# A change to a kernel

A Trainium2 kernel in raw Bass. Each change is traced through the code before it is run; then its result is given, and at the end why.

## The inputs

From the reference program:

~~~python
D_MODEL = 1024
BATCH = 1
SEQ = 128
DEPTH = 2
DEC_BATCH = 1
DEC_SEQ = 256
PAST_LEN = 128
GRID_W = 64
EPS = 1e-6
N_MOD = 6
POOL_GROUPS = 4
POOL_WINDOWS = (2, 4, 8, 16)
POOL_DIM = D_MODEL // 2
POOL_GROUP_DIM = POOL_DIM // POOL_GROUPS
ATT_HEADS = 4
ATT_QK_DIM = 64
ATT_V_DIM = 2 * ATT_QK_DIM
ATT_QK_TOTAL = ATT_HEADS * 2 * ATT_QK_DIM
ATT_DIM = ATT_HEADS * ATT_V_DIM
ROPE_BASE = 10000.0
Q_BLOCK = 128
SSD_DIM = D_MODEL // 2
SSD_HEAD_DIM = 64
SSD_HEADS = SSD_DIM // SSD_HEAD_DIM
SSD_GROUPS = 2
SSD_STATE = 128
SSD_CONV_W = 3
SSD_CHUNK = 128
SSD_XBC_DIM = SSD_DIM + 2 * SSD_GROUPS * SSD_STATE
MIX_DIM = POOL_DIM + ATT_DIM + SSD_DIM
IN_SIZES = (POOL_DIM, ATT_QK_TOTAL, ATT_QK_TOTAL, ATT_DIM, SSD_DIM, SSD_XBC_DIM, 2 * SSD_HEADS)
IN_DIM = sum(IN_SIZES)
FFN_DIM = ((8 * D_MODEL // 3 + 127) // 128) * 128
FFN_CONV_W = 3
kernel_name = 'hybrid_flow_prefix_trunk'
~~~

The reference program's inputs, by name, type and shape:

~~~text
x_prompt: float32 [1, 128, 1024]
x_sample: float32 [1, 256, 1024]
c: float32 [1, 1024]
cache_attn_k: float32 [1, 2, 128, 4, 2, 64]
cache_attn_v: float32 [1, 2, 128, 4, 128]
state_ssd: float32 [1, 2, 2, 8, 64, 128]
c_ctx: float32 [1024]
w_mod: float32 [2, 1024, 6144]
b_mod: float32 [2, 6144]
norm1_g: float32 [2, 1024]
w_in: float32 [2, 1024, 3600]
pool_w: float32 [2, 4, 128, 128]
pool_scale: float32 [2, 512]
att_lambda: float32 [2, 4, 64]
att_subln_g: float32 [2, 128]
ssd_conv_w: float32 [2, 3, 1024]
ssd_conv_b: float32 [2, 1024]
ssd_dt_bias: float32 [2, 2, 8]
ssd_A_log: float32 [2, 2, 8]
ssd_D: float32 [2, 8]
ssd_norm_g: float32 [2, 512]
w_gate: float32 [2, 1024, 3072]
b_gate: float32 [2, 3072]
w_branch: float32 [2, 1536, 1024]
w_out: float32 [2, 1024, 1024]
norm2_g: float32 [2, 1024]
ffn_w_up: float32 [2, 1024, 5632]
ffn_conv_w: float32 [2, 3, 5632]
ffn_conv_b: float32 [2, 5632]
ffn_w_down: float32 [2, 2816, 1024]
final_norm_g: float32 [1024]
~~~

## The kernel

This version passes the check below. Parts that the changes do not touch are left out, as marked.

~~~python
from contextlib import ExitStack
import numpy as np
import concourse.bass as bass
from concourse import mybir
F32 = mybir.dt.float32
F32R = mybir.dt.float32r
ALU = mybir.AluOpType
ACT = mybir.ActivationFunctionType
AX = mybir.AxisListType
P = 128
D = 1024
KT = D // P
DEPTH = 2
SEQ, LAT, PAST = 128, 256, 128
GRID_W = 64
EPS = 1e-6
GAP = 2
CTX0 = LAT + GAP
T = CTX0 + SEQ
# ... lines 20 to 22 left out
HEADS = 4
QK = 64
# ... lines 25 to 27 left out
PADL = 8
# ... lines 29 to 31 left out
FT = FFN // P
NEG = -1e30
XBC, UU, QQ, KK, VV, ZZ, GATE, BRANCH, OUT, UP, DOWN = (
# ... lines 35 to 41 left out
BANKS = 4
LN_EXP = "natural_log_exp_and_others"
DOWN_CUTS = ((0, 8), (8, 15), (15, FT))
UNITS = ([(XBC, j, 0) for j in range(8)] + [(UU, j, 0) for j in range(4)] + [(QQ, j, 0) for j in range(4)]
# ... lines 46 to 49 left out
NU = len(UNITS)
U_OF = {u: i for i, u in enumerate(UNITS)}
AHEAD = 3
NRAW, NMOD, NHL = 4, 2, 3
JOINT = 3
MODT = 6 * KT
MOD_HEAD = 2 * KT
# ... lines 57 to 60 left out
G2_LAST = UP0 + G2_EVERY * (MODT - MOD_G2) - 1
HEAD_LAST = DOWN0 + MOD_HEAD + 1
PREP = HEAD_LAST + 1
POOL_LO = range(AHEAD, AHEAD + 8)
MIX0 = U_OF[(ZZ, 0, 0)]
def closing_unit(g):
# ... lines 67 to 74 stand in the diff
        return [G_OF[(VV, c)] for c in range(NCH)] if part == 3 else []
    if kind == BRANCH:
        return [G_OF[(BRANCH, j)], G_OF[(BRANCH, j + 1)]]
    if kind == DOWN:
        return [G_OF[(DOWN, j)]] if part == 2 else []
# ... lines 80 to 104 left out
PAR = {}
_at = 0
for _name, _n in (("n2g", KT), ("pscale", 4), ("subg", 1), ("li", 1), ("oml", 1),
                  ("cw", 24), ("cb", 8), ("ssdg", 4), ("ssdD", 4), ("bgate", 24), ("fw", 6 * FT), ("fb", 2 * FT),
                  ("dtb", 16), ("alog", 16), ("lam", 4 * QK), ("wdt", KT * 16), ("plw", 4 * P)):
    PAR[_name] = (_at, _n)
    _at += _n
NPAR = _at
# ... lines 113 to 123 stand in the diff
NCONV = 8 + 2 * FT
M_DT, M_DTT, M_SM, M_PW, M_ATT, M_SSD, M_N2 = 1, 2, 3, 4, 8, 12, 14
S_TASKS = ((0, 0), (1, 1), (2, 0), (2, 1))
# ... lines 127 to 134 left out
def count(l, per, i):
    return l * per + i + 1
class Steps:
    def __init__(self, eng, sem):
        self.eng, self.sem, self.n = eng, sem, 0
    def then(self, ins):
        ins.then_inc(self.sem, 1)
        self.n += 1
        self.eng.wait_ge(self.sem, self.n)
def tables():
    t = np.zeros((P, NTAB), np.float32)
    def put(name, a):
        at, n = TAB[name]
        t[:, at:at + n] = a
# ... lines 149 to 158 left out
    half = QK // 2
# ... lines 160 to 169 left out
    edge = np.zeros((4, 2, PADL), np.float32)
    for g, w in enumerate(WINDOWS):
        h = w // 2
        for k in range(PADL):
            edge[g, 0, k] = 1.0 / (min(k, h) + h)
            tail = PADL - k
# ... lines 176 to 181 stand in the diff
    with ctx:
        def sb(name, shape, dt=F32, where=ctx):
            return where.enter_context(nc.sbuf_tensor(name, shape, dt))
        def sem(name):
            return ctx.enter_context(nc.semaphore(name))
        raw = sb("raw", [P, NRAW, P * KT])
        rawm = sb("rawm", [P, NMOD, P * KT])
        wh = sb("wh", [P, NHL, P * KT], F32R)
        wl = sb("wl", [P, NHL, P * KT], F32R)
        x = sb("x", [P, KT, T])
        hh = sb("hh", [P, KT, T], F32R)
        hl = sb("hl", [P, KT, T], F32R)
# ... lines 194 to 208 left out
        with ExitStack() as a:
            head = sb("head", [P, MOD_HEAD, P * KT], where=a)
        sb("main_region", [P, 24 * T + 8 * T + 4 * T + 4 * UW + HEADS * T])
        with ExitStack() as a:
            qt = sb("qt", [P, HEADS, T], where=a)
            kt_ = sb("kt", [P, HEADS, PAST + T], where=a)
            vv = sb("vv", [P, 4, 4 * P], where=a)
            pr = sb("pr", [P, 2, 2, PAST + LAT], where=a)
            at_ = sb("at", [P, 2, PAST + LAT], where=a)
        with ExitStack() as a:
            xt = sb("xt", [P, NCH, 4 * P], where=a)
            bg = sb("bg", [P, NCH, 4 * P], where=a)
            hst = sb("hst", [P, 4, 4 * P], where=a)
            xw = sb("xw", [P, 4 * P], where=a)
            with ExitStack() as b:
                rst = sb("rst", [P, 4, T], where=b)
            ee = sb("ee", [P, 2, 4 * P], where=a)
# ... lines 226 to 232 stand in the diff
            ml = sb("ml", [P, KT, T], F32R, where=a)
        sb("mixer_region", [P, 2 * HEADS * T + HEADS * PAST + 16 * P + 6 * (PAST + LAT)])
        cv = sb("cv", [P, 2, T])
        th = sb("th", [P, 2, T])
        sqa = sb("sqa", [P, T])
        rs = sb("rs", [P, T])
        prm = sb("prm", [P, NPAR])
        tb = sb("tb", [P, NTAB])
        wdh = sb("wdh", [P, KT * 16], F32R)
        wdl = sb("wdl", [P, KT * 16], F32R)
        mod = sb("mod", [P, MODT, 2])
        macc = sb("macc", [P, MODT, 2])
# ... lines 245 to 247 left out
        cs = sb("cs", [P, 2 * KT])
        csh = sb("csh", [P, 2 * KT])
        cst = sb("cst", [P, 2 * KT])
# ... lines 251 to 269 left out
        bm = sb("bm", [P, NBIAS])
        acc = [ctx.enter_context(nc.psum_tensor(f"acc{i}", [P, 512], F32)) for i in range(BANKS)]
        misc = ctx.enter_context(nc.psum_tensor("misc", [P, 512], F32))
        mix5 = ctx.enter_context(nc.psum_tensor("mix5", [P, 512], F32))
        mix6 = ctx.enter_context(nc.psum_tensor("mix6", [P, 512], F32))
        mix7 = ctx.enter_context(nc.psum_tensor("mix7", [P, 512], F32))
# ... lines 276 to 282 stand in the diff
            return prm[:, at:at + n]
        def tab_(name):
            at, n = TAB[name]
            return tb[:, at:at + n]
        ident, ones, le, ge, gt, lt = (tab_(n) for n in ("ident", "ones", "le", "ge", "gt", "lt"))
        tri, neg = (le, ge), (tab_("negf"), tab_("negb"))
        cos, sin = tab_("cos"), tab_("sin")
        edge = tab_("edge").rearrange("p (g s k) -> p g s k", g=4, s=2)
# ... lines 291 to 296 stand in the diff
        fg_in = sem("fg_in")
        par_in = sem("par_in")
        cache_in = sem("cache_in")
# ... lines 300 to 302 left out
        hi_done = sem("hi_done")
        lo_done = sem("lo_done")
        pool_lo_done = sem("pool_lo_done")
# ... lines 306 to 310 left out
        cs_ready = sem("cs_ready")
        cs_tanh = sem("cs_tanh")
        cs_half = sem("cs_half")
        mod_read = sem("mod_read")
        misc_done = sem("misc_done")
        att_ss = sem("att_ss")
        z_ss = sem("z_ss")
        zeroed = sem("zeroed")
        sq_done = sem("sq_done")
        sq_sum = sem("sq_sum")
        rs_ready = sem("rs_ready")
        h_full = sem("h_full")
        h_hi = sem("h_hi")
        h_lo = sem("h_lo")
# ... lines 325 to 385 left out
        SP_N1, SP_OP, SP_OT, SP_Z, SP_MG, SP_N2, SP_FF = 0, 8, 12, 16, 20, 28, 36
        NSPLIT = SP_FF + FT
# ... lines 388 to 393 left out
        def wait_lo(eng, n):
            on_pool, number = lo_number(n)
            eng.wait_ge(pool_lo_done if on_pool else lo_done, number)
        def group_done(eng, l, g):
            eng.wait_ge(unit_used, count(l, NU, closing_unit(g)))
# ... lines 399 to 404 left out
        def misc_read(eng, l, i):
            if i == 0 or i == M_N2:
                eng.wait_ge(rs_ready, count(l, 2, i == M_N2))
# ... lines 408 to 415 left out
            elif i < M_SSD:
                eng.wait_ge(att_ss, count(l, HEADS, i - M_ATT))
            else:
                eng.wait_ge(z_ss, count(l, 2, i - M_SSD))
        block = ctx.enter_context(nc.Block())
        @block.sync
# ... lines 422 to 439 stand in the diff
                    sp.dma_start(raw[:, raw_slot(u), 0:COLS[u]], wstream[i, :, 0:COLS[u]]) \
                        .then_inc(raw_in[raw_slot(u)], 16)
                else:
                    n = MOD_NO[l, u]
                    if n >= NMOD:
                        sp.wait_ge(mod_used, n - NMOD + 1)
                    sp.dma_start(rawm[:, n % NMOD, :], wstream[i, :, :]).then_inc(mod_in[n % NMOD], 16)
        @block.gpsimd
        def _(pool):
# ... lines 449 to 454 stand in the diff
                    if j == 0:
                        if not first:
# ... lines 457 to 473 stand in the diff
                    pool.wait_ge(hi_done, count(l, NU, u))
                    s, n = (l * NU + u) % NHL, COLS[u]
                    nc.gpsimd.tensor_tensor(wl[:, s, 0:n], raw[:, raw_slot(u), 0:n], wh[:, s, 0:n].bitcast(F32),
                                            ALU.subtract).then_inc(pool_lo_done, 1)
# ... lines 478 to 484 stand in the diff
                nc.gpsimd.memset(ot[:, :, LAT:CTX0], 0.0).then_inc(pads, 1)
                pool.wait_ge(pads, l + 1)
                tmp = [gates[:, 20:22, :].rearrange("p a t -> p (a t)")[:, 0:UW],
                       gates[:, 22:24, :].rearrange("p a t -> p (a t)")[:, 0:UW]]
                for j in range(4):
                    pool.wait_ge(u_in, count(l, 4, j))
                    step.then(nc.gpsimd.tensor_tensor(tmp[0][:, 1:UW], ut[:, j, 0:UW - 1], ut[:, j, 1:UW], ALU.add))
                    lo, cur = 1, 0
# ... lines 493 to 501 left out
                    for (a, b), u0 in zip(SEGS, (ULAT, UCTX)):
# ... lines 503 to 507 left out
                        ins = nc.gpsimd.tensor_tensor(out[:, a:b], out[:, a:b], ut[:, j, u0:u0 + n], ALU.subtract)
# ... lines 509 to 512 left out
                pool.wait_ge(qk_done, count(l, 2 * HEADS, 2 * HEADS - 1))
                pool.dma_start(newk[l], kt_[:, :, PAST + CTX0:PAST + T]).then_inc(k_out, 16)
                pool.wait_ge(v_in, count(l, NCH, NCH - 1))
                pool.dma_start(newv[l], vv[:, 3, :]).then_inc(v_out, 16)
# ... lines 517 to 524 left out
                for j in range(KT):
                    pool.wait_ge(gb_done, count(l, 24, KT + j))
                    nc.gpsimd.tensor_tensor(gates[:, j, :], gates[:, j, :], gates[:, KT + j, :], ALU.add).then_inc(mg_done, 1)
                sum_squares(l, False, KT * (2 * l + 1))
                group_done(pool, l, G_OF[(OUT, KT - 1)])
                pool.dma_start(crow[:, :, :], cvec_rows).then_inc(crow_in, 16)
                if l + 1 < DEPTH:
                    pool.wait_ge(h_full, count(l, NFULL, NFULL - 1))
                    load_params(l + 1)
                for j in range(KT):
                    pool.wait_ge(sq_done, KT * (2 * l + 2) + j + 1)
                    if j == 0:
# ... lines 537 to 543 stand in the diff
                pool.dma_start(y[:, j, :], gates[:, j, :]).then_inc(y_out, 16)
            pool.wait_ge(y_out, 16 * KT)
            pool.wait_ge(st_out, 32 * DEPTH)
            pool.wait_ge(k_out, 16 * DEPTH)
            pool.wait_ge(v_out, 16 * DEPTH)
        @block.tensor
        def _(pe):
# ... lines 551 to 568 stand in the diff
                elif l:
                    misc_read(pe, l - 1, NMISC - 1)
            def three(out, sh, sl, mhi, mlo, start, stop):
                mm(out, sh, mhi, start=start, stop=False)
                mm(out, sh, mlo, start=False, stop=False)
                return mm(out, sl, mhi, start=False, stop=stop)
            def unit(l, u):
                kind, j, part = UNITS[u]
                s = (l * NU + u) % NHL
                wait_lo(pe, l * NU + u)
# ... lines 579 to 584 left out
                if kind == VV:
                    for kk in range(2):
                        k = 2 * part + kk
                        for c in range(NCH):
                            g = G_OF[(VV, c)]
                            bank = open_bank(g) if k == 0 else acc[g % BANKS]
# ... lines 591 to 594 left out
                elif kind == BRANCH:
                    b = j // KT
                    src = ((hh, hl, 0), (hh, hl, 4), (osh, osl, 0))[b]
                    for jj in range(2):
                        g = G_OF[(BRANCH, j + jj)]
                        bank = open_bank(g)
                        for k in range(4):
                            if jj == 0 and j % KT == 0:
                                pe.wait_ge(h_lo, count(l, NSPLIT, (SP_OP, SP_OT, SP_Z)[b] + k))
# ... lines 604 to 606 left out
                elif kind == DOWN:
                    g = G_OF[(DOWN, j)]
                    k0, k1 = DOWN_CUTS[part]
                    bank = open_bank(g) if part == 0 else acc[g % BANKS]
                    for k in range(k0, k1):
                        if j == 0:
                            pe.wait_ge(h_lo, count(l, NSPLIT, SP_FF + k))
                        w1, w2 = blk(k - k0)
                        last = three(bank[:, 0:T], w1, w2, ah[:, k, :], al[:, k, :], k == 0, k == FT - 1)
                else:
                    g = G_OF[(kind, j)]
                    bank = open_bank(g)
                    first = SP_MG if (kind, j) == (OUT, 0) else None
                    srch, srcl = (mh, ml) if kind == OUT else (hh, hl)
                    for k in range(KT):
                        if first is not None:
                            pe.wait_ge(h_lo, count(l, NSPLIT, first + k))
# ... lines 624 to 626 left out
            def joint(l, u0, split0):
                kind = UNITS[u0][0]
                banks = []
                for i in range(JOINT):
                    wait_lo(pe, l * NU + u0 + i)
# ... lines 632 to 634 left out
                    banks.append(acc[g % BANKS])
                def product(i, k):
                    s = (l * NU + u0 + i) % NHL
# ... lines 638 to 645 stand in the diff
                pe.wait_ge(h_lo, count(l, NSPLIT, split0 + KT - 1))
                for i in range(JOINT):
                    product(i, KT - 2)
                    product(i, KT - 1).then_inc(unit_used, 1)
            def time_steps(l):
# ... lines 651 to 655 left out
                last.then_inc(misc_done, 1)
            def time_transposes(l):
# ... lines 658 to 661 left out
                last.then_inc(misc_done, 1)
            def cumulative(l):
# ... lines 664 to 669 left out
                mm(mz[:, 4 * n:6 * n], ones, adt[:, :], start=True, stop=True).then_inc(misc_done, 1)
            def scores(l, i):
                h, t = divmod(i, NCH)
                nk, k0 = (PAST + LAT, 0) if t < 2 else (SEQ, PAST + CTX0)
                if t == 0:
                    pe.wait_ge(qk_done, count(l, 2 * HEADS, 2 * h + 1))
# ... lines 676 to 679 left out
                for m_, bank in enumerate((mix5, mix6)):
                    q = slice(QK * m_, QK * m_ + QK)
                    last = mm(bank[:, 0:nk], qt[q, h, CHUNK0[t]:CHUNK0[t] + P], kt_[q, h, k0:k0 + nk],
                              start=True, stop=True)
                last.then_inc(s_done, 1)
            def transposes(l, i):
                n = 3 if i % NCH < 2 else 1
                pe.wait_ge(a_done, count(l, NATT, i))
# ... lines 688 to 694 stand in the diff
            def values(l, i):
                h, t = divmod(i, NCH)
                if i == 0:
# ... lines 698 to 765 left out
            def mixers(l, s):
# ... lines 767 to 778 left out
                if SLOT_PW <= s < SLOT_PW + 4:
# ... lines 780 to 782 left out
                    mm(mz, prm_("plw", P * j, P), gates[:, 16 + j, :], start=True, stop=True).then_inc(misc_done, 1)
# ... lines 784 to 787 left out
                if SLOT_X <= s < SLOT_X + HEADS:
# ... lines 789 to 791 left out
                    mm(mz, ones, rst[:, h, :], start=True, stop=True).then_inc(misc_done, 1)
# ... lines 793 to 798 left out
                if SLOT_RMS <= s < SLOT_RMS + 2:
                    g = s - SLOT_RMS
                    misc_turn(l, M_SSD + g)
                    pe.wait_ge(zsq_done, l + 1)
# ... lines 803 to 810 stand in the diff
                for u in range(NU):
                    if u in (0, UP0):
                        if u:
                            mean_squares(l, M_N2, 2 * l + 1)
                        joint(l, u, SP_N2 if u else SP_N1)
                    elif u not in (1, 2, UP0 + 1, UP0 + 2):
                        unit(l, u)
# ... lines 818 to 824 stand in the diff
            af = nc.scalar.activation
            step = Steps(act, act_step)
            eps = tab_("eps")
            def hi(l, u):
                act.wait_ge(raw_in[raw_slot(u)], raw_value(l, u))
                if l * NU + u >= NHL:
                    act.wait_ge(unit_used, l * NU + u - NHL + 1)
                s, n = (l * NU + u) % NHL, COLS[u]
                af(wh[:, s, 0:n], raw[:, raw_slot(u), 0:n], ACT.Copy).then_inc(hi_done, 1)
            def inv_rms(l, i, n):
                act.wait_ge(misc_done, count(l, NMISC, i))
                if i:
                    act.wait_ge(h_full, count(l, NFULL, F_N1 + KT - 1))
                elif l:
                    act.wait_ge(h_full, count(l - 1, NFULL, F_N2 + KT - 1))
                step.then(af(rs[:, :], mz, ACT.Ln, bias=eps, scale=1.0 / n))
                af(rs[:, :], rs[:, :], ACT.Exp, scale=-0.5).then_inc(rs_ready, 1)
            def high(l, full, dst, src):
                if full is not None:
                    act.wait_ge(h_full, count(l, NFULL, full))
                af(dst, src, ACT.Copy).then_inc(h_hi, 1)
            def ahead(l, u):
                n = l * NU + u + AHEAD
                if n < DEPTH * NU:
                    hi(n // NU, n % NU)
            def norm(l, nth, split0, scale, shift0):
# ... lines 851 to 862 stand in the diff
                    act.wait_ge(wdc_done, l)
                af(eal[:, :], prm_("alog", 0, 16), ACT.Exp)
                af(wdh[:, :], prm_("wdt", 0, KT * 16), ACT.Copy).then_inc(wd_hi, 1)
                act.wait_ge(lam_sum, l + 1)
                af(lams[:, 2:4], lams[:, 0:2], ACT.Exp).then_inc(lam_exp, 1)
            def row_tanh(n):
                act.wait_ge(crow_in, 16 * (n + 1))
                for v in range(2):
                    if v:
                        act.wait_ge(crow_ready, 2 * n + v)
                    af(junk_ffn[:, 0, :], crow[:, v, :], ACT.Tanh, scale=0.5).then_inc(crow_tanh, 1)
            def square(first, j, after):
                if after is not None:
                    act.wait_ge(x_new, after + 1)
                if j >= 2:
                    act.wait_ge(sq_sum, first + j - 1)
                af(th[:, j % 2, :], x[:, j, :], ACT.Square).then_inc(sq_done, 1)
            def evac(l, g):
                kind, j = GROUPS[g]
                bank = acc[g % BANKS]
                group_done(act, l, g)
                if kind in (XBC, UP):
# ... lines 885 to 888 left out
                    if kind == XBC and j < 2 or kind == UP and j < 2:
                        act.wait_ge(h_lo, count(l, NSPLIT, (SP_N1 if kind == XBC else SP_N2) + KT - 1))
                    elif kind == UP and b_ == 1:
                        act.wait_ge(h_lo, count(l, NSPLIT, SP_FF + j // 2 - 1))
# ... lines 893 to 896 left out
                elif kind == UU:
                    act.wait_ge(pads, l + 1)
                    af(ut[:, j, ULAT:ULAT + LAT], bank[:, 0:LAT], ACT.Copy)
                    af(ut[:, j, UCTX:UCTX + SEQ], bank[:, CTX0:T], ACT.Copy).then_inc(u_in, 1)
                elif kind in (QQ, KK):
                    dst = qt[:, j, :] if kind == QQ else kt_[:, j, PAST:PAST + T]
                    af(dst, bank[:, 0:T], ACT.Copy).then_inc(qk_in, 1)
# ... lines 904 to 934 left out
            def mixers(l, s):
# ... lines 936 to 973 left out
                if SLOT_X <= s < SLOT_X + HEADS:
                    h = s - SLOT_X
                    act.wait_ge(misc_done, count(l, NMISC, M_ATT + h))
                    af(rst[:, h, :], mz, ACT.Copy).then_inc(att_ss, 1)
                    if h == HEADS - 1:
                        act.wait_ge(att_ss, count(l, HEADS, h))
                        act.preload_act_table_set(LN_EXP)
                        step.then(af(rst[:, :, :], rst[:, :, :], ACT.Ln, bias=eps, scale=1.0 / P))
                        af(rst[:, :, :], rst[:, :, :], ACT.Exp, scale=-0.5).then_inc(ors_done, 1)
                if SLOT_S + 2 <= s < SLOT_S + 4:
# ... lines 984 to 987 left out
                    af(end_state[k - 2], mix7[:, :], ACT.Copy).then_inc(st_done, 1)
                if scan_task(s) is not None:
# ... lines 990 to 997 left out
                    af(ee[:, :, :], ee[:, :, :], ACT.Exp).then_inc(e_done, 1)
                if s == SLOT_RMS - 1:
                    act.wait_ge(yz_done, count(l, NY, NY - 1))
                    act.wait_ge(y_done, count(l, NY, NY - 1))
                    af(rst[:, :, :], zz[:, :, :], ACT.Square).then_inc(zsq_done, 1)
                if SLOT_RMS <= s < SLOT_RMS + 2:
                    g = s - SLOT_RMS
                    act.wait_ge(misc_done, count(l, NMISC, M_SSD + g))
                    af(rst[:, 2 * g, :], mz, ACT.Copy).then_inc(z_ss, 1)
                    if g == 1:
                        act.preload_act_table_set(LN_EXP)
                        act.wait_ge(z_ss, count(l, 2, g))
                        for g_ in range(2):
                            step.then(af(rst[:, 2 * g_, :], rst[:, 2 * g_, :], ACT.Ln, bias=eps, scale=0.5 / P))
                            last = af(rst[:, 2 * g_, :], rst[:, 2 * g_, :], ACT.Exp, scale=-0.5)
                        last.then_inc(zrs_done, 1)
            act.wait_ge(cs_half, 1)
# ... lines 1015 to 1027 stand in the diff
                if l == 0:
                    params(l)
                act.wait_ge(par_ready, l + 1)
                for u in range(NU):
# ... lines 1032 to 1047 left out
                    for g in done:
                        kind, j = GROUPS[g]
                        if kind in (XBC, UP):
                            conv_silu(l, g)
                            if kind == UP and j % 2:
# ... lines 1053 to 1059 stand in the diff
                        s = u - MIX0
                        if s == SLOT_SPLIT:
                            group_done(act, l, G_OF[(GATE, 23)])
# ... lines 1063 to 1076 left out
        def _(dve):
            ts, tt, stt = nc.vector.tensor_scalar, nc.vector.tensor_tensor, nc.vector.scalar_tensor_tensor
            step = Steps(dve, dve_step)
            def lo(l, u):
                if u in POOL_LO:
                    return
                dve.wait_ge(hi_done, count(l, NU, u))
                s, n = (l * NU + u) % NHL, COLS[u]
                tt(wl[:, s, 0:n], raw[:, raw_slot(u), 0:n], wh[:, s, 0:n].bitcast(F32), ALU.subtract).then_inc(lo_done, 1)
            def low(l, i, dst, src, high_):
                dve.wait_ge(h_hi, count(l, NSPLIT, i))
                tt(dst, src, high_.bitcast(F32), ALU.subtract).then_inc(h_lo, 1)
            def ahead(l, u):
# ... lines 1090 to 1096 stand in the diff
                        dve.wait_ge(h_lo, count(l, NSPLIT, split0 + j - 2))
# ... lines 1098 to 1106 stand in the diff
                          bm[:, at + t0:at + t1].unsqueeze(2).to_broadcast([P, t1 - t0, 2]), ALU.add)
            def rows_silu(n):
                for v in range(2):
                    dve.wait_ge(crow_tanh, 2 * n + v + 1)
                    stt(out=crow[:, v, :], in0=junk_ffn[:, 0, :], scalar=1.0, in1=crow[:, v, :], op0=ALU.add,
                        op1=ALU.mult).then_inc(crow_ready, 1)
                dve.wait_ge(crow_ready, 2 * n + 2)
            def modulation(l, u):
# ... lines 1115 to 1118 left out
                junk = junk_front if u < UP0 else junk_ffn
# ... lines 1120 to 1125 left out
            def summed(lb, t0, t1):
                at = MODT * lb
                step.then(stt(out=mod[:, t0:t1, :], in0=macc[:, t0:t1, :], scalar=0.5,
                              in1=bm[:, at + t0:at + t1].unsqueeze(2).to_broadcast([P, t1 - t0, 2]), op0=ALU.mult,
                              op1=ALU.add))
            def scale_of(dst, weight, t0, j0=0, j1=KT):
                step.then(ts(dst[:, j0:j1, :], mod[:, t0 + j0:t0 + j1, :], 1.0, None, ALU.add))
                return tt(dst[:, j0:j1, :], dst[:, j0:j1, :],
                          weight[:, j0:j1].unsqueeze(2).to_broadcast([P, j1 - j0, 2]), ALU.mult)
# ... lines 1135 to 1151 stand in the diff
                lp = prm_("lam", 0, 4 * QK).rearrange("p (a b d) -> p a b d", a=2, b=2)
                step.then(tt(lamt[:, :, :], lp[:, :, 0, :], lp[:, :, 1, :], ALU.mult))
                nc.vector.reduce_sum(lams[:, 0:2], lamt[:, :, :], AX.X).then_inc(lam_sum, 1)
# ... lines 1155 to 1162 left out
                stt(out=nlam[:, :], in0=lams[:, 3:4], scalar=lams[:, 2:3], in1=prm_("li"), op0=ALU.subtract,
                    op1=ALU.subtract).then_inc(par_ready, 1)
                dve.wait_ge(par_ready, l + 1)
            def taps(l, g):
# ... lines 1167 to 1171 left out
                bank = acc[g % BANKS]
# ... lines 1173 to 1175 left out
                stt(out=b[:, 0:T - 1], in0=bank[:, 1:T], scalar=prm_(w, 3 * tile + 2), in1=b[:, 0:T - 1],
                    op0=ALU.mult, op1=ALU.add).then_inc(cv_done, 1)
            def conv_result(l, g):
# ... lines 1179 to 1187 left out
                else:
                    dve.wait_ge(cv_out, count(l, 8 + FT, 8 + j // 2))
                    dve.wait_ge(cv_done, count(l, NCONV, 8 + j))
                    tt(cv[:, 1, :], th[:, 0, :], cv[:, 1, :], ALU.mult).then_inc(h_full, 1)
# ... lines 1192 to 1299 left out
            def mixers_a(l, s):
# ... lines 1301 to 1326 left out
                if SLOT_PW <= s < SLOT_PW + 4:
                    j = s - SLOT_PW
                    dve.wait_ge(misc_done, count(l, NMISC, M_PW + j))
                    ts(ut[:, j, 0:T], mz, prm_("pscale", j), None, ALU.mult).then_inc(op_done, 1)
# ... lines 1331 to 1337 left out
            def mixers_b(l, s):
# ... lines 1339 to 1361 left out
                if s == SLOT_RMS + 1:
                    dve.wait_ge(zrs_done, l + 1)
                    for i in range(4):
                        stt(out=zz[:, i, :], in0=zz[:, i, :], scalar=prm_("ssdg", i), in1=rst[:, 2 * (i // 2), :],
                            op0=ALU.mult, op1=ALU.mult).then_inc(zn_done, 1)
                    for i in range(4):
                        low(l, SP_Z + i, osl[:, i, :], zz[:, i, :], osh[:, i, :])
            low_merged = []
# ... lines 1370 to 1384 stand in the diff
                    norm(l, 0, SP_N1)
                for u in range(NU):
                    if u == UP0:
                        norm(l, 1, SP_N2)
                        rows_silu(l + 1)
                    if u == PREP and l + 1 < DEPTH:
                        params(l + 1)
                        summed(l + 1, 0, MOD_HEAD)
                        scale_of(sc1, norm1_weight(l + 1), KT).then_inc(scale_ready, 1)
# ... lines 1394 to 1407 left out
                    for g in done:
# ... lines 1409 to 1415 left out
                        if kind == ZZ:
                            dve.wait_ge(z_tanh, count(l, 4, j))
                            stt(out=zz[:, j, :], in0=th[:, j % 2, :], scalar=1.0, in1=acc[g % BANKS][:, 0:T],
                                op0=ALU.add, op1=ALU.mult).then_inc(z_done, 1)
# ... lines 1420 to 1442 left out
def _stream(w_in, w_gate, w_branch, w_out, w_up, w_down, w_mod):
# ... lines 1444 to 1446 left out
    for what, n in [("mod", m) for m in range(MODT)] + [("w", u) for u in range(NU)]:
        if what == "mod":
            a = w_mod[:, P * n:P * n + P].T
        else:
            kind, j, part = UNITS[n]
# ... lines 1452 to 1471 left out
def kernel(**inputs):
# ... lines 1473 to 1480 left out
    for l in range(DEPTH):
# ... lines 1482 to 1495 left out
        for name, a in cols.items():
            at, n = PAR[name]
# ... lines 1498 to 1516 left out
        "xs": token_tiles(v["x_sample"][0]),
        "xp": token_tiles(v["x_prompt"][0]),
# ... lines 1519 to 1540 left out
    return tuple(np.ascontiguousarray(a[None]) for a in (yt[CTX0:], yt[:LAT], nk, nv, ns))
~~~

## The check

Each version is built for the chip and then run in the instruction-level simulator with its race detector on. The run must end, and the outputs must be finite and agree with the reference within bounds. A version can fail by a data race, a semaphore race, a deadlock, NaN or inf, wrong values, a read of memory that it has not written, or a refusal by the build. The simulator fills memory that was never written with NaN and refuses most reads of bytes that still belong to an earlier tile. The race detector takes semaphore waits and drains, with what follows from them, as order. Queue order serves between TensorE's matmuls and transposes, except in the row-tile case below; on another engine it does not order a compute instruction's write after an earlier compute instruction's read, whatever the distance. It also counts as data races, when nothing orders them, two engines on one PSUM bank and 32-partition quadrant, reads included; two matmuls from different row tiles of one tiling mode into one bank and quadrant; and two Pool instructions in which different Q7 cores both read or both write the same 16 partitions, the cores being counted from each operand's start partition. A wait on an engine's compute instruction covers its earlier compute instructions. Most reads of SBUF or PSUM bytes last written under another tensor's name are refused, padding included.

## Change 1, to the kernel above

~~~diff
--- before.py
+++ after.py
@@ -67,8 +67,8 @@
     kind, j = GROUPS[g]
     return U_OF[{VV: (VV, 0, 3), BRANCH: (BRANCH, j - j % 2, 0), DOWN: (DOWN, j, 2)}.get(kind, (kind, j, 0))]
 def lo_number(n):
-    on_pool = n % NU in POOL_LO
-    return on_pool, sum((i % NU in POOL_LO) == on_pool for i in range(n + 1))
+    on_pool = n % NU in POOL_LO or n < AHEAD
+    return on_pool, sum((i % NU in POOL_LO or i < AHEAD) == on_pool for i in range(n + 1))
 def done_after(u):
     kind, j, part = UNITS[u]
     if kind == VV:
@@ -113,11 +113,12 @@
 NBIAS = DEPTH * (MODT + KT)
 TAB = {}
 _at = 0
-for _name, _n in (("ident", P), ("ones", P), ("le", P), ("ge", P), ("gt", P), ("lt", P), ("negf", P), ("negb", P),
-                  ("cos", LAT), ("sin", LAT), ("edge", 64), ("eps", 1)):
+for _name, _n in (("ones", P), ("eps", 1), ("sel", 2), ("ident", P), ("le", P), ("ge", P), ("gt", P), ("lt", P),
+                  ("negf", P), ("negb", P), ("cos", LAT), ("sin", LAT), ("edge", 64)):
     TAB[_name] = (_at, _n)
     _at += _n
 NTAB = _at
+TAB_FIRST = TAB["ident"][0]
 NATT = HEADS * NCH
 NY = NCH * SSD_G
 NMISC = 15
@@ -176,6 +177,7 @@
             edge[g, 1, k] = 1.0 / (min(tail, h) + h)
     put("edge", edge.reshape(1, 64))
     put("eps", EPS)
+    put("sel", np.arange(P)[:, None] % 32 == np.arange(2)[None, :])
     return t
 def build(nc, wstream, whead, par, bias, tab, xs, xp, cvec, cvec_rows, kc, vc, st0, fng, y, newk, newv, news):
     ctx = ExitStack()
@@ -226,7 +228,9 @@
             eb = sb("eb", [P, 2, 4 * P], where=a)
         with ExitStack() as a:
             junk_ffn = sb("junk_ffn", [P, 2, D], where=a)
-            sb("under_crow", [P, 2 * HEADS * T + HEADS * PAST + 16 * P - 2 * D], where=a)
+            sq0 = sb("sq0", [P, KT, T], where=a)
+            cpad = sb("cpad", [P, KT, 32], where=a)
+            part = sb("part", [P, 2 * P], where=a)
             crow = sb("crow", [P, 2, D], where=a)
         with ExitStack() as a:
             mh = sb("mh", [P, KT, T], F32R, where=a)
@@ -276,7 +280,6 @@
         dtc = gates[:, 13, :]
         end_state = [b[:, :, :].rearrange("p a t -> p (a t)")[:, 0:4 * P] for b in (th, cv)]
         modp = mix7[:, 0:2 * MODT]
-        modq = mix6[:, 0:2 * MODT]
         mz = misc[:, 0:T]
         def prm_(name, i=0, n=1):
             at = PAR[name][0] + i
@@ -291,6 +294,9 @@
         cs_in = sem("cs_in")
         x_in = sem("x_in")
         tab_in = sem("tab_in")
+        ones_in = sem("ones_in")
+        part_done = sem("part_done")
+        part_in = sem("part_in")
         head_in = [sem(f"head_in{j}") for j in range(KT)]
         head_done = sem("head_done")
         scale_ready = sem("scale_ready")
@@ -422,18 +428,20 @@
         def _(sp):
             sp.dma_start(cs[:, :], cvec).then_inc(cs_in, 16)
             sp.dma_start(bm[:, :], bias).then_inc(cs_in, 16)
-            sp.dma_start(x[:, :, 0:LAT], xs).then_inc(x_in, 16)
-            sp.dma_start(x[:, :, CTX0:T], xp).then_inc(x_in, 16)
-            sp.dma_start(tb[:, :], tab).then_inc(tab_in, 16)
+            sp.dma_start(tb[:, 0:TAB_FIRST], tab[:, 0:TAB_FIRST]).then_inc(ones_in, 16)
             def load_head(j):
                 sp.dma_start(head[:, 2 * j:2 * j + 2, :], whead[j].rearrange("p (a c) -> p a c", a=2)) \
                     .then_inc(head_in[j], 16)
-            for j in range(KT // 2):
+            load_head(0)
+            sp.dma_start(x[:, :, 0:LAT], xs).then_inc(x_in, 16)
+            sp.dma_start(x[:, :, CTX0:T], xp).then_inc(x_in, 16)
+            for j in range(1, KT // 2):
                 load_head(j)
             for i, (l, kind, u) in enumerate(STREAM):
                 if i == JOINT:
                     for j in range(KT // 2, KT):
                         load_head(j)
+                    sp.dma_start(tb[:, TAB_FIRST:NTAB], tab[:, TAB_FIRST:NTAB]).then_inc(tab_in, 16)
                 if kind == "w":
                     if l or u >= NRAW:
                         wait_lo(sp, l * NU + u - NRAW)
@@ -449,6 +457,7 @@
             step = Steps(pool, pool_step)
             nc.gpsimd.memset(x[:, :, LAT:CTX0], 0.0).then_inc(zeroed, 1)
             nc.gpsimd.memset(cv[:, :, :], 0.0).then_inc(zeroed, 1)
+            nc.gpsimd.memset(cpad[:, :, :], 0.0).then_inc(zeroed, 1)
             def sum_squares(l, first, base):
                 for j in range(KT):
                     pool.wait_ge(sq_done, base + j + 1)
@@ -457,17 +466,22 @@
                             pool.wait_ge(misc_done, count(l, NMISC, 0))
                         nc.gpsimd.tensor_copy(sqa[:, :], th[:, 0, :]).then_inc(sq_sum, 1)
                     else:
-                        pool.wait_ge(sq_sum, base + j)
+                        pool.wait_ge(sq_sum, base + j - KT)
                         nc.gpsimd.tensor_tensor(sqa[:, :], sqa[:, :], th[:, j % 2, :], ALU.add).then_inc(sq_sum, 1)
             def load_params(l):
                 pool.dma_start(prm[:, :], par[l]).then_inc(par_in, 16)
             pool.dma_start(crow[:, :, :], cvec_rows).then_inc(crow_in, 16)
+            for u in range(AHEAD):
+                pool.wait_ge(hi_done, count(0, NU, u))
+                nc.gpsimd.tensor_tensor(wl[:, u, :], raw[:, u, :], wh[:, u, :].bitcast(F32), ALU.subtract) \
+                    .then_inc(pool_lo_done, 1)
             load_params(0)
             pool.dma_start(fg[:, :], fng).then_inc(fg_in, 16)
-            sum_squares(0, True, 0)
             for l in range(DEPTH):
                 if l:
                     group_done(pool, l - 1, G_OF[(OUT, KT - 1)])
+                else:
+                    pool.wait_ge(h_lo, SP_N1 + KT)
                 pool.dma_start(kt_[:, :, 0:PAST], kc[l]).then_inc(cache_in, 16)
                 pool.dma_start(vv[:, 0, :], vc[l]).then_inc(cache_in, 16)
                 for u in POOL_LO:
@@ -478,7 +492,7 @@
                 if l:
                     group_done(pool, l - 1, NG - 1)
                 else:
-                    pool.wait_ge(head_done, 2)
+                    pool.wait_ge(head_done, KT // 2)
                 for c0, c1 in ((0, PADL), (ULAT + LAT, UCTX), (UCTX + SEQ, UW)):
                     nc.gpsimd.memset(ut[:, :, c0:c1], 0.0)
                 nc.gpsimd.memset(gates[:, 16:20, LAT:CTX0], 0.0)
@@ -537,7 +551,7 @@
                         pool.wait_ge(misc_done, count(l, NMISC, M_N2))
                         nc.gpsimd.tensor_copy(sqa[:, :], th[:, 0, :]).then_inc(sq_sum, 1)
                     else:
-                        pool.wait_ge(sq_sum, KT * (2 * l + 2) + j)
+                        pool.wait_ge(sq_sum, KT * (2 * l + 1) + j)
                         nc.gpsimd.tensor_tensor(sqa[:, :], sqa[:, :], th[:, j % 2, :], ALU.add).then_inc(sq_sum, 1)
             for j in range(KT):
                 pool.wait_ge(y_ready, j + 1)
@@ -551,18 +565,29 @@
             mm = nc.tensor.matmul
             def mean_squares(l, i, nth):
                 misc_turn(l, i)
-                pe.wait_ge(sq_sum, KT * (nth + 1))
+                pe.wait_ge(sq_sum, KT * nth)
                 mm(mz, ones, sqa[:, :], start=True, stop=True).then_inc(misc_done, 1)
-            def modulation_head(half):
-                bank = (modp, modq)[half]
-                for j in range(half * KT // 2, (half + 1) * KT // 2):
-                    if j == KT // 2 - 1:
-                        mean_squares(0, 0, 0)
+            def shift_pair(p):
+                if p:
+                    pe.wait_ge(part_in, p)
+                for j in (2 * p, 2 * p + 1):
                     pe.wait_ge(head_in[j], 16)
-                    for k in range(KT):
-                        last = mm(bank[:, 2 * j:2 * j + 2], head[:, 2 * j, P * k:P * k + P],
-                                  cs[:, 2 * k:2 * k + 2], start=(k == 0), stop=(k == KT - 1))
+                for k in range(KT):
+                    g = k % 4
+                    last = mm(mix6[32 * g:32 * g + 32, 0:2 * P], cpad[:, k, :], head[:, 4 * p:4 * p + 3:2, P * k:P * k + P],
+                              start=(k < 4), stop=(k >= 4))
+                last.then_inc(part_done, 1)
+            def shift_sums(p):
+                pe.wait_ge(part_in, p + 1)
+                for i in range(2):
+                    last = mm(modp[:, 2 * (2 * p + i):2 * (2 * p + i) + 2], part[:, P * i:P * i + P], tab_("sel"),
+                              start=True, stop=True)
                 last.then_inc(head_done, 1)
+            def first_squares():
+                for j in range(KT):
+                    pe.wait_ge(sq_done, j + 1)
+                    last = mm(mz, ones, sq0[:, j, :], start=(j == 0), stop=(j == KT - 1))
+                last.then_inc(misc_done, 1)
             def misc_turn(l, i):
                 if i:
                     misc_read(pe, l, i - 1)
@@ -638,8 +663,9 @@
                     return three(banks[i][:, 0:T], wh[:, s, P * k:P * k + P], wl[:, s, P * k:P * k + P], hh[:, k, :],
                                  hl[:, k, :], k == 0, k == KT - 1)
                 for k in range(KT - 2):
-                    if l == 0 and u0 == 0 and k == KT // 2:
-                        modulation_head(1)
+                    if l == 0 and u0 == 0 and k in (2, 4):
+                        shift_pair(k // 2 + 1)
+                        shift_sums(k // 2 + 1)
                     pe.wait_ge(h_lo, count(l, NSPLIT, split0 + k))
                     for i in range(JOINT):
                         product(i, k)
@@ -688,7 +714,7 @@
                 if i:
                     pe.wait_ge(at_done, count(l, NATT, i - 1))
                 elif l == 0:
-                    pe.wait_ge(mod_read, 2)
+                    pe.wait_ge(scale_ready, KT // 2)
                 for b in range(n):
                     last = nc.tensor.transpose(mix7[:, P * b:P * b + P], pr[:, i % 2, 0, P * b:P * b + P], ident)
                 last.then_inc(tr_done, 1)
@@ -803,8 +829,12 @@
                     mm(mz, ones, rst[:, 2 * g, :], start=True, stop=False)
                     mm(mz, ones, rst[:, 2 * g + 1, :], start=False, stop=True).then_inc(misc_done, 1)
             pe.wait_ge(cs_ready, 1)
-            pe.wait_ge(tab_in, 16)
-            modulation_head(0)
+            pe.wait_ge(ones_in, 16)
+            shift_pair(0)
+            first_squares()
+            shift_sums(0)
+            shift_pair(1)
+            shift_sums(1)
             for l in range(DEPTH):
                 if l:
                     mean_squares(l, 0, 2 * l)
@@ -818,7 +848,7 @@
                     if MIX0 <= u <= MIX0 + SLOT_RMS + 1:
                         mixers(l, u - MIX0)
             misc_turn(DEPTH, 0)
-            pe.wait_ge(sq_sum, KT * (2 * DEPTH + 1))
+            pe.wait_ge(sq_sum, KT * 2 * DEPTH)
             mm(mz, ones, sqa[:, :], start=True, stop=True).then_inc(misc_done, 1)
         @block.scalar
         def _(act):
@@ -851,12 +881,22 @@
                 for j in range(KT):
                     b = cv[:, j % 2, :]
                     act.wait_ge(h_full, count(l, NFULL, (F_N2 if nth else F_N1) + j))
-                    act.wait_ge(scale_ready, 2 * l + 3 if nth else 2 * l + 2 if l or j >= KT // 2 else 1)
+                    if l == 0 and nth == 0:
+                        if j % 2 == 0 and 2 <= j <= KT - 4:
+                            shift_part(j // 2 + 1)
+                        act.wait_ge(scale_ready, j // 2 + 1)
+                    else:
+                        act.wait_ge(scale_ready, KT // 2 + 2 * l + nth)
                     for v, (a0, a1) in enumerate(SEGS):
                         last = af(b[:, a0:a1], b[:, a0:a1], ACT.Identity, bias=mod[:, shift0 + j, v:v + 1],
                                   scale=scale[:, j, v:v + 1])
                     step.then(last)
                     high(l, None, hh[:, j, :], b)
+            def shift_part(p):
+                act.wait_ge(part_done, p + 1)
+                if p:
+                    act.wait_ge(head_done, p)
+                af(part[:, :], mix6[:, 0:2 * P], ACT.Copy).then_inc(part_in, 1)
             def params(l):
                 act.wait_ge(par_in, 16 * (l + 1))
                 if l:
@@ -1015,13 +1055,17 @@
             af(cst[:, :], csh[:, :], ACT.Tanh).then_inc(cs_tanh, 1)
             row_tanh(0)
             act.wait_ge(x_in, 32)
-            act.wait_ge(zeroed, 2)
+            act.wait_ge(zeroed, 3)
             for j in range(KT):
-                square(0, j, None)
-            act.wait_ge(tab_in, 16)
+                af(sq0[:, j, :], x[:, j, :], ACT.Square).then_inc(sq_done, 1)
+            act.preload_act_table_set(LN_EXP)
+            act.wait_ge(ones_in, 16)
             for l in range(DEPTH):
+                if l == 0:
+                    shift_part(0)
                 inv_rms(l, 0, D)
                 if l == 0:
+                    shift_part(1)
                     for u in range(AHEAD):
                         hi(l, u)
                 norm(l, 0, SP_N1, sc1, 0)
@@ -1053,7 +1097,7 @@
                                 high(l, F_FF + j // 2, ah[:, j // 2, :], cv[:, 1, :])
                         if kind in (OUT, DOWN):
                             first = KT * (2 * l + (kind == DOWN))
-                            square(KT + first, j, first + j)
+                            square(first, j, first + j)
                         if kind == BRANCH and j >= 2 * KT:
                             high(l, F_MG + j - 2 * KT, mh[:, j - 2 * KT, :], cv[:, j % 2, :])
                     if MIX0 <= u <= MIX0 + SLOT_RMS + 1:
@@ -1090,7 +1134,7 @@
                 n = l * NU + u + AHEAD
                 if n < DEPTH * NU:
                     lo(n // NU, n % NU)
-            def norm(l, nth, split0, after_half=None):
+            def norm(l, nth, split0):
                 dve.wait_ge(rs_ready, 2 * l + nth + 1)
                 for j in range(KT):
                     if j >= 2:
@@ -1098,9 +1142,15 @@
                     tt(cv[:, j % 2, :], x[:, j, :], rs[:, :], ALU.mult).then_inc(h_full, 1)
                     if j:
                         low(l, split0 + j - 1, hl[:, j - 1, :], cv[:, (j - 1) % 2, :], hh[:, j - 1, :])
-                    if j == KT // 2 and after_half:
-                        after_half()
                 low(l, split0 + KT - 1, hl[:, KT - 1, :], cv[:, (KT - 1) % 2, :], hh[:, KT - 1, :])
+            def first_norm(p):
+                for j in (2 * p, 2 * p + 1):
+                    if p:
+                        low(0, SP_N1 + j - 2, hl[:, j - 2, :], cv[:, j % 2, :], hh[:, j - 2, :])
+                        dve.wait_ge(h_lo, count(0, NSPLIT, SP_N1 + j - 2))
+                    else:
+                        dve.wait_ge(rs_ready, 1)
+                    tt(cv[:, j % 2, :], x[:, j, :], rs[:, :], ALU.mult).then_inc(h_full, 1)
             def biased(bank, lb, t0, t1):
                 at = MODT * lb
                 return tt(mod[:, t0:t1, :], bank[:, 2 * t0:2 * t1].rearrange("p (t v) -> p t v", v=2),
@@ -1135,17 +1185,17 @@
             def norm1_weight(l):
                 at = DEPTH * MODT + l * KT
                 return bm[:, at:at + KT]
-            def head_half(half):
-                j0, j1 = half * KT // 2, (half + 1) * KT // 2
-                for j in range(j0, j1):
+            def scale_sums(p):
+                for j in (2 * p, 2 * p + 1):
                     dve.wait_ge(head_in[j], 16)
-                    for v, junk in enumerate((junk_ffn[:, 0, :], vv[:, 1:3, :].rearrange("p a c -> p (a c)"))):
-                        step.then(stt(out=junk, in0=head[:, 2 * j + 1, :], scalar=1.0, in1=crow[:, v, :], op0=ALU.mult,
-                                      op1=ALU.mult, accum_out=macc[:, KT + j, v:v + 1]))
+                    for v in range(2):
+                        step.then(stt(out=junk_ffn[:, v, :], in0=head[:, 2 * j + 1, :], scalar=1.0, in1=crow[:, v, :],
+                                      op0=ALU.mult, op1=ALU.mult, accum_out=macc[:, KT + j, v:v + 1]))
+            def scale_pair(p):
+                j0, j1 = 2 * p, 2 * p + 2
                 summed(0, KT + j0, KT + j1)
-                dve.wait_ge(head_done, half + 1)
-                biased((modp, modq)[half], 0, j0, j1).then_inc(mod_read, 1)
-                dve.wait_ge(mod_read, half + 1)
+                dve.wait_ge(head_done, p + 1)
+                biased(modp, 0, j0, j1)
                 scale_of(sc1, norm1_weight(0), KT, j0, j1).then_inc(scale_ready, 1)
             def params(l):
                 dve.wait_ge(par_in, 16 * (l + 1))
@@ -1370,15 +1420,26 @@
             dve.wait_ge(cs_in, 32)
             ts(csh[:, :], cs[:, :], 0.5, None, ALU.mult).then_inc(cs_half, 1)
             dve.wait_ge(cs_tanh, 1)
-            stt(out=cs[:, :], in0=cst[:, :], scalar=1.0, in1=csh[:, :], op0=ALU.add, op1=ALU.mult).then_inc(cs_ready, 1)
-            dve.wait_ge(zeroed, 2)
+            dve.wait_ge(zeroed, 3)
+            stt(out=cpad[:, :, 0:2], in0=cst[:, :].rearrange("p (k v) -> p k v", v=2), scalar=1.0,
+                in1=csh[:, :].rearrange("p (k v) -> p k v", v=2), op0=ALU.add, op1=ALU.mult).then_inc(cs_ready, 1)
             for l in range(DEPTH):
                 if l == 0:
                     rows_silu(0)
-                    head_half(0)
-                    for u in range(AHEAD):
-                        lo(l, u)
-                    norm(l, 0, SP_N1, lambda: head_half(1))
+                    scale_sums(0)
+                    scale_sums(1)
+                    scale_pair(0)
+                    first_norm(0)
+                    scale_pair(1)
+                    first_norm(1)
+                    scale_sums(2)
+                    scale_pair(2)
+                    first_norm(2)
+                    scale_sums(3)
+                    scale_pair(3)
+                    first_norm(3)
+                    for j in (KT - 2, KT - 1):
+                        low(0, SP_N1 + j, hl[:, j, :], cv[:, j % 2, :], hh[:, j, :])
                     dve.wait_ge(tab_in, 16)
                     params(l)
                 else:
~~~

### Trace

1. The hunks in order.
 - `lo_number`: the first `AHEAD` units of layer 0 are counted on `pool_lo_done`.
 - Table order: `ones`, `eps`, `sel` come first, `TAB_FIRST` follows them, and `sel` is filled.
 - `junk_ffn` overlay: `under_crow` becomes `sq0`, `cpad`, `part`. `modq` goes. Semaphores `ones_in`, `part_done`, `part_in` are new.
 - Sync queue: the table load is split; head loads are reordered.
 - Pool: a third `zeroed` memset, the first three low halves, `sq_sum` offsets lowered by KT, new waits on `h_lo` and `head_done`.
 - TensorE: `shift_pair` (bank mix6), `shift_sums` (bank mix7 through `modp`), `first_squares` (misc), and calls inside `joint`. The wait on `mod_read` becomes `scale_ready`.
 - ScalarE: `shift_part`, `scale_ready` counts, `sq0` squares.
 - VectorE: `first_norm`, `scale_sums`, `scale_pair`, `cpad` write, new start sequence.

2. Overlay size. With T = 386, the old `under_crow` is 2·4·386 + 4·128 + 16·128 − 2048 = 3088 + 512 + 2048 − 2048 = 3600 words. The new three are 8·386 + 256 + 256 = 3600. So `crow` keeps its address at 5648 words and nothing grows in this region.

3. Are overlay bytes overwritten early? The cache loads go to `kt_[:, :, 0:PAST]` and `vv[:, 0, :]`, over `junk_ffn` and `sq0`. Pool now does `pool.wait_ge(h_lo, SP_N1 + KT)`, value 8, which is the last `low` of the first norm. By then VectorE has finished all `scale_sums`, and `sq0` was read before `misc_done`, hence before `rs_ready`. The gates memsets wait for `head_done` 4 as well, which covers the TensorE reads of `head`. Closed.

4. The small sums. `cpad` is zeroed by Pool, then VectorE waits `zeroed` 3 and writes columns 0:2, incrementing `cs_ready`; TensorE waits for that. In `shift_pair(p)` the stationary operand is 128 by 32 and the moving operand `head[:, 4p:4p+3:2, ...]` is blocks 4p and 4p+2, giving 256 columns. Output goes to partitions 32g to 32g+31, with k = g starting and k = g+4 stopping. The PSUM page of the Trainium skill says that a zero region is bank by quadrant, so the four groups do not clear each other. Contraction uses all 128 rows, so no different row tiles are involved. All 128 partitions are written before `part` is copied. `sel[q, v]` is 1 for q % 32 = v, so `shift_sums` adds the four quadrants into column v. Values agree with the old head sum.

5. mix6 and `part` reuse. `shift_pair(1)` waits `part_in` 1, so ScalarE has read mix6. `shift_part(p)` waits `head_done` p, so TensorE has read `part` for p − 1 before the overwrite. Closed by those two waits.

6. mix7 reuse. All four `shift_sums` write one bank: pair p writes `modp` columns 4p to 4p+3. VectorE reads the same bank in `biased(modp, 0, j0, j1)` after `dve.wait_ge(head_done, p + 1)`. Formerly the two halves used mix7 and mix6, so a read of one half never met a write of the other. Is each read of pair p ordered before the write of pair p+1?
 - p = 1 to 2: `shift_sums(2)` waits `part_in` 3, from `shift_part(2)`, which ScalarE calls in `norm` at j = 2 after `h_full` reaches 3. That third increment comes in `first_norm(1)`, after `scale_pair(1)`. Ordered.
 - p = 2 to 3: `shift_part(3)` comes at j = 4 after `h_full` 5, in `first_norm(2)`, after `scale_pair(2)`. Ordered.
 - p = 0 to 1: `shift_sums(1)` waits `part_in` 2, from `shift_part(1)`. ScalarE issues that right after `inv_rms(l, 0, D)`, before `norm`. Its waits are `part_done` 2 and `head_done` 1, both from TensorE. `inv_rms` for layer 0 waits only `misc_done` and its own step.

7. Can another path order that pair? Earlier on ScalarE, `row_tanh(0)` waits `crow_ready`, and `cs_ready` precedes TensorE; both VectorE increments precede `scale_sums(0)`. `scale_pair(0)` comes after `scale_sums(0)` and `scale_sums(1)`, and its outward signal is `scale_ready`, first awaited in `norm` after `shift_part(1)`. In `shift_pair(1)` TensorE waits only `part_in` 1 and `head_in[2]`, `head_in[3]`. In the other direction, `biased` for pair 0 needs from TensorE only `head_done` 1, which is the earlier `shift_sums(0)`; `rs_ready` is awaited only after it. So neither order holds. VectorE reads mix7 columns 0:4 on 128 partitions while TensorE may write columns 4:8 of the same bank and quadrants. Disjoint columns do not help: the PSUM page of the Trainium skill states that a different address in the same bank and quadrant still collides. This is a data race under the check's rule.

8. Remaining counts. `pool_lo_done` gets 3 from units 0 to 2 and then continues with units 3 to 10 of layer 0; VectorE's `ahead` begins at unit 3 and its `lo` returns at once for units in `POOL_LO`, so no unit is done twice. `sq_done` starts with 8 from `sq0` and `sq_sum` starts at zero, so the first later sum has sq offset 8 and sum offset 0; `mean_squares(0, M_N2, 1)` waits 8, layer 1 waits 16, and the final one 32. These agree.

9. Is there a cycle? TensorE in `joint` at k = 2 needs `part_in` 3, which needs `first_norm(1)`, which needs `head_done` 2 from before the joint. At k = 4 it needs `h_lo` for k = 2, 3, supplied in `first_norm(2)` after `head_done` 3. ScalarE at j = 4 waits `part_done` 4, which depends on hh blocks 2 and 3, already made. No cycle. Pool's wait on `hi_done` follows `shift_part(1)`, which needs only early head loads.

10. The table split. `ones`, `eps` and `sel` are covered by `ones_in` on both TensorE and ScalarE. VectorE waits `tab_in` before `params`, and ScalarE's main loop waits `par_ready`. The later TensorE reads of `ident` stand partly in lines left out and are not judged.

11. Weighing. Overlay, quadrant sums, counts and progress close. The mix7 conflict between `biased` of pair 0 and `shift_sums(1)` has no ordering semaphore on any schedule and falls in the prologue, ahead of any output. The forecast is a data race on a PSUM bank.

Verdict before the run: it fails with a data race (chance of passing: 5 in 100).

### Result

The version failed with a data race.

~~~text
PsumBankConflict: PSUM bank conflict (core 0): PE WRITE(mix7) and the earlier DVE READ(mix7) both use PSUM bank 7, partitions 0-31, and nothing orders them: the earlier instruction is DVE instruction #14 and engine PE is only synchronized with DVE instructions through #3.
Prior Instruction I-11842 : DVE TensorTensor wait:S[head_done]>=1 out=[dt.float32@mod_set:[[96, 128], [1, 4]]] in=[dt.float32@mix7_set:[[512, 128], [1, 4]], dt.float32@bm_set:[[112, 128], [1, 2], [0, 2]]] op=AluOpType.add 
Current Instruction I-1223 :  PE Matmult wait:S[part_in]>=2 out=[dt.float32@mix7_set+4:[[512, 128], [1, 2]]] in=[dt.float32@tb_set+129:[[1603, 128], [1, 2]], dt.float32@part_set:[[256, 128], [1, 128]]] start_tensor_calc=True stop_tensor_calc=True tile_size=(128, 128) tile_position=(0, 0) 
  Fi
~~~

## Trying a fix

Steps 6 and 7 found this fault: the DVE read in `biased` behind `head_done` 1 meets the PE write at `mix7_set+4` behind `part_in` 2, in bank 7. `shift_sums` must await the preceding pair's `scale_ready`, which follows that read.

~~~diff
--- before.py
+++ after.py
@@ -579,4 +579,6 @@
                 last.then_inc(part_done, 1)
             def shift_sums(p):
+                if p:
+                    pe.wait_ge(scale_ready, p)
                 pe.wait_ge(part_in, p + 1)
                 for i in range(2):
~~~

`scale_ready` reaches p after `biased` of pair p - 1, so each mix7 write now follows the preceding read. `scale_pair(0)` needs only `head_done` 1 and early loads, and pairs 1 and 2 signal before the `h_full` counts that release later parts, so no cycle appears. No storage or count changes. The remaining risk is a fault hidden in unprinted lines, such as a table read that relied on the old TensorE wait on `tab_in`. Chance of passing: 82 in 100.

The patched version passed the check.

The pass confirms the order of pair 0's read before pair 1's write; the patched version was not run on a chip. It cures the fault, but TensorE also waits for `scale_of`. The waits of pairs 2 and 3 repeat order already held. Given up beyond the fault is overlap of `shift_sums(1)` with `scale_of` of pair 0; an increment of `mod_read` on `biased`, with a wait on it in `shift_sums`, would order the read and leave that overlap. The forecast's "needs only `head_done` 1 and early loads" is false: `rows_silu(0)` first awaits `crow_tanh`.

## Why change 1 failed

The deciding rule, in the check's terms and on the Trainium skill's PSUM page, is by bank and quadrant, so two engines need order between them even at disjoint columns. The version before the change kept its two halves in mix7 and mix6.

The PSUM page says a chip does not arbitrate: overlapping accesses raise `PSUM_COLLISION` and readers mostly get wrong data.

The trace in hindsight. Steps 6 and 7 hold and decided the case. Step 9 is wrong that `shift_part(1)` "needs only early head loads": it also waits for `head_done` 1, and before that TensorE waits for `cs_ready`, `ones_in` and `sq_done`. None of these needs Pool to get past its wait on `hi_done`, so the finding of no cycle stands. Step 10 left the TensorE reads of `ident` open because lines were left out; the patched version keeps the split table load and passed, so the check found no fault there. It also keeps the overlay of step 3 and the counts of step 8. The patch adds waits to those that step 9 followed, and the run ended, so they close no cycle. No second fault showed.

To carry over. When a change merges small PSUM results into one bank and splits their production into more stages, check for each stage that its TensorE write and the previous stage's VectorE read are ordered, one way or the other. Disjoint columns of one bank and quadrant do not separate them.
